# A change to a kernel

A Trainium2 kernel in raw Bass. Each change is traced through the code before it is run; then its result is given, and at the end why.

## The inputs

From the reference program:

~~~python
D_MODEL = 1024
BATCH = 1
SEQ = 512
DEPTH = 2
N_MIXERS = 2
N_SSM_LAYERS = (DEPTH + 1) // 2
N_ATT_LAYERS = DEPTH // 2
SSM_WIDTH = D_MODEL // 2
SSM_CH = 16
SSM_GROUPS = SSM_WIDTH // SSM_CH
SSM_STATE = 64
DT_MIN, DT_MAX = 1e-3, 1e-1
HEAD_DIM = 64
N_HEADS = D_MODEL // HEAD_DIM
N_KV_HEADS = N_HEADS // 4
KV_GROUP = N_HEADS // N_KV_HEADS
IDX_HEADS = max(4, D_MODEL // 128)
IDX_DIM = 64
TOPK_MAX = 256
Q_BLOCK = 128
ROPE_THETA = 10000.0
ATT_SPLITS = (N_HEADS * HEAD_DIM, N_KV_HEADS * HEAD_DIM, N_KV_HEADS * HEAD_DIM,
              IDX_HEADS * IDX_DIM, IDX_DIM, IDX_HEADS)
ATT_IN_COLS = sum(ATT_SPLITS)
D_FF = 4 * D_MODEL
NORM_EPS = 1e-6
DEPTH_2 = 1
GRID_W = 64
CTX_LEN = 256
A_HEADS = 8
A_KV_HEADS = 2
A_GROUP = A_HEADS // A_KV_HEADS
A_WIDTH = A_HEADS * HEAD_DIM
B_HEADS = 4
B_V_DIM = 2 * HEAD_DIM
B_WIDTH = B_HEADS * B_V_DIM
N_BRANCH = 2
A_Q_COLS = A_HEADS * HEAD_DIM
A_KV_COLS = A_KV_HEADS * HEAD_DIM
B_QK_COLS = B_HEADS * 2 * HEAD_DIM
def setup_inputs(seed=0):
    out = dict(first_inputs(seed))
    for name, value in second_inputs(seed + 1).items():
        if name != "x":
            out[name + "_2"] = value
    return out
def setup_inputs(seed=0):
    import zlib
    import numpy as np
    out = dict(_drawn_inputs(seed))
    spreads = {}
    factors = {'ssm_lam_re': 8.0,
     'ctx_2': 5.786,
     'b_ada_2': 4.837,
     'norm_attn_2': 8.0,
     'q_norm_a_2': 8.0,
     'k_norm_a_2': 8.0,
     'q_norm_b_2': 8.0,
     'k_norm_b_2': 8.0,
     'lambda_q1_2': 8.0,
     'lambda_k1_2': 8.0,
     'lambda_q2_2': 8.0,
     'lambda_k2_2': 8.0,
     'subln_b_2': 8.0,
     'norm_mlp_2': 4.029,
     'router_b_2': 8.0,
     'b_gate_2': 8.0,
     'b_up_2': 8.0,
     'b_down_2': 46.318}
    for name, (base, spread) in spreads.items():
        noise = np.random.default_rng([zlib.crc32(name.encode()), seed]).standard_normal(out[name].shape)
        drawn = base * np.exp(spread * noise) if base else spread * noise
        out[name] = __import__('jax').numpy.asarray(drawn.astype(out[name].dtype))
    for name, factor in factors.items():
        out[name] = (out[name] * factor).astype(out[name].dtype)
    return out
~~~

## The kernel

This version passes the check below. Parts that the changes do not touch are left out, as marked.

~~~python
import math
from contextlib import ExitStack
import numpy as np
import concourse.bass as bass
from concourse import mybir
F32 = mybir.dt.float32
F32R = mybir.dt.float32r
I32 = mybir.dt.int32
U32 = mybir.dt.uint32
ALU = mybir.AluOpType
ACT = mybir.ActivationFunctionType
AX = mybir.AxisListType
P = 128
D = 1024
DT = D // P
S = 512
# ... lines 17 to 19 left out
NB = 512
NSLOT = 3
CHUNK = 8 * NB
PIECE = CHUNK // 2
DFF = 4096
SSM_W = 512
WT = SSM_W // P
NJ = 16
SSM_CH = 16
RUN = 8
NRUN = S // RUN
HD = 64
# ... lines 32 to 49 left out
TWO_PI_HI, TWO_PI_MID = 6.28125, 0.0019350051879882812
TWO_PI_LO = float(2 * np.pi - 6.28125 - 0.0019350051879882812)
ROUND = 1.5 * 2.0 ** 23
PI_F = 3.1415925
# ... lines 54 to 60 left out
NCOLS = _n
# ... lines 62 to 76 left out
FIRST = {}
# ... lines 78 to 84 left out
class Count:
    def __init__(self, sem):
        self.sem, self.n = sem, 0
    def by(self, instruction):
        instruction.then_inc(self.sem, 1)
        self.n += 1
        return self.n
    def then_wait(self, engine, instruction):
        engine.wait_ge(self.sem, self.by(instruction))
# ... lines 94 to 109 left out
class Kernel:
    def __init__(self, nc, ctx, io):
        self.nc, self.ctx, self.io = nc, ctx, io
# ... lines 113 to 123 left out
        self.resid = sb("resid", ST * D)[:, :].rearrange("p (t d) -> p t d", t=ST)
        operand, (self.operand_r,) = sb_both("operand", DT * KEYS + 2 * D)
        self.operand = operand[:, :]
        self.turned = operand[:, 0:DT * KEYS].rearrange("p (k s) -> p k s", k=DT)
# ... lines 128 to 130 left out
        self.arena, self.arena_r = sb_both("arena", 9 * CHUNK, 9)
        self.ring = self.arena[:, 0:NSLOT * CHUNK].rearrange("p (n c) -> p n c", n=NSLOT)
        self.work = self.arena[:, (NSLOT + 1) * CHUNK:9 * CHUNK]
        self.small, (self.small_r,) = sb_both("small", 2304)
        self.cols = sb("cols", NCOLS)
# ... lines 136 to 142 left out
        self.decay, self.cos1, self.sin1, self.silu_c = (self.ssm_cols[:, NJ * i:NJ * (i + 1)] for i in range(4))
        self.head_gains = self.small[:, 2048:2304]
        self.neg_lam = self.stat[:, 63:64]
        self.psum = ctx.enter_context(nc.psum_tensor("banks", [P, 8, NB], F32))
        self.loaded = [self.sem(f"weights_in_slot{i}") for i in range(NSLOT)]
    def sem(self, name):
        self.stage_sems.append(self.nc.alloc_semaphore(name=name))
        return self.stage_sems[-1]
    def col(self, name, i=0, n=None):
        at, width = COLS[name]
        return self.cols[:, at + i:at + (i + n if n else width)]
    def cst(self, name):
        at, width = CONST[name]
        return self.const[:, at:at + width]
    def load_chunk(self, sp, n):
        if n < NDENSE:
            sp.dma_start(self.ring[:, n % NSLOT, 0:DENSE_USED[n]],
                         self.io["dense"][n, :, 0:DENSE_USED[n]]).then_inc(self.loaded[n % NSLOT], 16)
# ... lines 161 to 164 left out
    def chunk(self, pe, n, width):
        pe.wait_ge(self.loaded[n % NSLOT], 16 * (n // NSLOT + 1))
        return self.ring[:, n % NSLOT, 0:DENSE_USED[n]].rearrange("p (k n) -> p k n", n=width)
    def piece(self, n, m):
        at = slice((m % 2) * PIECE, (m % 2 + 1) * PIECE)
        slot = (n + m // 2) % NSLOT
        return self.ring[:, slot, at], self.arena_r[slot][:, at], self.arena_r[NSLOT][:, at]
    def split_high(self, act, n, m, used, done):
        chunk = n + m // 2
        act.wait_ge(self.loaded[chunk % NSLOT], 16 * (chunk // NSLOT + 1))
        if m >= 2:
            act.wait_ge(used, m - 1)
        raw, low, high = self.piece(n, m)
        self.nc.scalar.activation(high, raw, ACT.Copy).then_inc(done, 1)
    def split_low(self, n, m, done):
        raw, low, high = self.piece(n, m)
        self.nc.vector.tensor_tensor(low, raw, high.bitcast(F32), ALU.subtract).then_inc(done, 1)
    def parts(self, n, m, tiles):
        raw, low, high = self.piece(n, m)
        return [x.rearrange("p (k n) -> p k n", k=tiles) for x in (high, low)]
def exact_product(nc, out, left, right, start, stop):
# ... lines 186 to 206 stand in the diff
    rows = k.work[:, 16384:16384 + ST * D].rearrange("p (t d) -> p t d", t=ST)
    ssq, mean, root, rstd = (k.stat[:, 4 * i:4 * i + tiles] for i in range(4))
    names = ("squares", "mean", "root", "rstd", "rows", "transposed", "placed_act", "high", "low")
    squares, mean_ready, root_ready, rstd_ready, rows_ready, transposed, placed_act, high, low = (k.sem(f"{tag}_{n}") for n in names)
    n = tiles * P
    with nc.Block() as block:
        @block.scalar
        def _(act):
# ... lines 215 to 220 left out
            for d in range(DT if split else 0):
                act.wait_ge(transposed, d + 1)
                nc.scalar.activation(k.x_high[:, d, :], k.psum[:, d, :], ACT.Identity,
                                     scale=scale[:, d:d + 1]).then_inc(placed_act, 1)
            for d in range(1, 1 if split else DT, 2):
                act.wait_ge(transposed, d + 1)
                nc.scalar.activation(k.turned[:, d, at:at + n], k.psum[:, d, 0:n], ACT.Identity,
                                     scale=scale[:, d:d + 1],
# ... lines 229 to 255 left out
        def _(pe):
            for t in range(tiles):
                pe.wait_ge(rows_ready, t + 1)
                for d in range(DT):
                    i = nc.tensor.transpose(k.psum[:, d, t * P:(t + 1) * P], rows[:, t, d * P:(d + 1) * P], k.cst("ident"))
                    if t == tiles - 1:
                        i.then_inc(transposed, 1)
# ... lines 263 to 275 left out
        def _(sp):
            if normed:
                sp.dma_start(row_tile, row.partition_broadcast(P)).then_inc(row_in, 16)
            for c in range(chunks):
                sp.wait_ge(used, 2 * (c + 1))
                k.load_chunk(sp, chunk0 + c + NSLOT)
# ... lines 282 to 347 left out
def mlp_hidden(k, tag, chunk0):
# ... lines 349 to 352 left out
    high, low, used, product, clipped, squared = (k.sem(f"{tag}_{n}") for n in names)
# ... lines 354 to 356 left out
        def _(sp):
            for c in range(8):
                sp.wait_ge(product, 4 * (c + 1))
                k.load_chunk(sp, chunk0 + c + NSLOT)
# ... lines 361 to 394 left out
        def _(dve):
            for m in range(1, PIECES_W1):
                dve.wait_ge(high, m)
                k.split_low(chunk0, m, low)
        @block.gpsimd
        def _(pool):
            for n in range(32):
                pool.wait_ge(clipped, n + 1)
                nc.gpsimd.tensor_tensor(hidden[:, n, :], relu[:, n % 2, :], relu[:, n % 2, :],
                                        ALU.mult).then_inc(squared, 1)
# ... lines 405 to 419 stand in the diff
    sq = [misc[:, 896 + NJ * i:896 + NJ * (i + 1)] for i in range(3)]
# ... lines 421 to 427 stand in the diff
    pprod = [w[:, 10240 + 64 * n:10240 + 64 * (n + 1)] for n in range(4)]
    cos, sin = (k.small[:, 1024 * n:1024 * (n + 1)].rearrange("p (j s) -> p j s", j=NJ) for n in range(2))
# ... lines 430 to 438 stand in the diff
    octet = lambda x: x.rearrange("p (q i s) -> p q i s", q=4, i=2)
    rot = [octet(spare[:, 512 * n:512 * (n + 1)]) for n in range(4)]
    flat_in = [spare[:, 2048 + 512 * n:2048 + 512 * (n + 1)] for n in range(2)]
    flat_out = [spare[:, 3072 + 512 * n:3072 + 512 * (n + 1)] for n in range(2)]
    decay = [k.operand[:, 4096 + 512 * h:4096 + 512 * (h + 1)] for h in range(2)]
    state = [k.operand[:, 5120 + 1040 * n:5120 + 1040 * (n + 1)].rearrange("p (j s) -> p j s", j=NJ) for n in range(2)]
    by_half = lambda x, h: x.rearrange("p (i q) s -> p q i s", q=4)[:, :, 2 * h:2 * h + 2, :]
# ... lines 446 to 483 stand in the diff
                    pe.sem_inc(released, 1)
                if n >= 1:
                    pe.wait_ge(ada_copied, n)
                    for f in range(4):
                        col = 2 * (4 * ADA_ORDER[n - 1] + f)
                        i = nc.tensor.matmul(mod_psum[:, col:col + 2], mod_rows[:, f * P:(f + 1) * P], k.cst("sel"),
                                             start=True, stop=True)
                    i.then_inc(ada_turned, 1)
            def turn(i):
                for part in range(2):
                    pe.wait_ge(opened_g, 4 * i + 2 * part + 2)
                    for h in range(2):
                        if i:
                            pe.wait_ge(g_kept_dve if h else g_kept_act, 2 * (i - 1) + part + 1)
                        for d in range(4):
# ... lines 499 to 505 stand in the diff
                    for q in range(4):
                        t = nc.tensor.matmul(k.psum[32 * q:32 * q + 32, 7, 0:RUN * 32], open_g[i % 2][part][:, 0, q, :],
                                             grams[part][:, 4 * i + q, 0:RUN, :].rearrange("p d c -> p (d c)"),
                                             start=(part == 0), stop=(part == 1), tile_position=(0, 32 * q))
                t.then_inc(tap_product, 1)
            def gather(h):
                for i in (2 * h, 2 * h + 1):
                    for part in range(2):
                        at = 128 * (i % 2) + 64 * part
# ... lines 515 to 525 stand in the diff
            uw = k.chunk(pe, FIRST["ssm_in"], NB)
            for n in range(WT):
                for d in range(DT):
                    i = nc.tensor.matmul(k.psum[:, n, :], uw[:, d, n * P:(n + 1) * P], k.turned[:, d, 0:S],
                                         start=(d == 0), stop=(d == DT - 1))
# ... lines 531 to 558 stand in the diff
                                     start=(d == 0), stop=False)
            for i in range(WT):
                pe.wait_ge(states, 2 * (i // 2) + 2)
# ... lines 562 to 571 stand in the diff
                act.wait_ge(ada_done, n + 1)
                if n:
                    act.wait_ge(ada_turned, n)
                nc.scalar.activation(mod_rows, k.psum[:, 4 + n % 2, :], ACT.Copy).then_inc(ada_copied, 1)
            def open_up_g(i):
                for part, ready in enumerate((g_re, g_im)):
                    act.wait_ge(ready, i + 1)
                    if i >= 2:
                        act.wait_ge(tap_product, i - 1)
                    for g in range(2):
                        rows = slice(64 * g, 64 * g + 64)
                        nc.scalar.activation(open_g[i % 2][part][rows, :, :, 16 * g:16 * g + 16], gpart[2 * part][rows],
                                             ACT.Copy).then_inc(opened_g, 1)
            def open_up_h(i):
                for part, ready in enumerate((h_re, h_im)):
# ... lines 587 to 593 stand in the diff
                    act.wait_ge(g_turned, 4 * i + 2 * part + 1)
                    nc.scalar.activation(into[part][:, i, 0:4, :], k.psum[:, 2 * part, :].rearrange("p (d s) -> p d s", d=4),
                                         ACT.Copy).then_inc(g_kept_act, 1)
                act.wait_ge(tap_product, i + 1)
                for q in range(4):
# ... lines 599 to 635 stand in the diff
            own = Count(dve_done)
# ... lines 637 to 667 stand in the diff
            for out, x, y, op in (("fr", "re1", "im", ALU.add), ("fi", "im", "re1", ALU.subtract)):
                step(V.tensor_tensor(v["a"], v[x], lr, ALU.mult))
# ... lines 670 to 676 stand in the diff
            V.tensor_tensor(bprod[:, 1], raw[:, 1], fi, ALU.mult)
            V.tensor_tensor(bprod[:, 2], raw[:, 1], fr, ALU.mult)
            V.tensor_tensor(bprod[:, 3], raw[:, 0], fi, ALU.mult)
            V.memset(power[0][:, 0, :], 1.0)
            V.memset(power[1][:, 0, :], 0.0)
            V.tensor_copy(power[0][:, 1, :], v["re"])
            V.tensor_copy(power[1][:, 1, :], v["im"])
# ... lines 684 to 728 left out
            def keep(i):
                for part in range(2):
                    dve.wait_ge(g_turned, 4 * i + 2 * part + 2)
                    V.tensor_copy(into[part][:, i, 4:8, :], k.psum[:, 2 * part + 1, :].rearrange("p (d s) -> p d s", d=4)).then_inc(g_kept_dve, 1)
            for i in range(WT):
                four = slice(4 * i, 4 * i + 4)
                shape = [P, RUN, 4, SSM_CH]
                br, bi = (bbar[:, n, four, :].unsqueeze(1).broadcast_to(shape) for n in range(2))
# ... lines 737 to 755 stand in the diff
                i_re.then_inc(h_re, 1)
                dve.wait_ge(h_re, i + 1)
                V.tensor_tensor(hpart[2], cr, pi, ALU.mult)
                step(V.tensor_tensor(hpart[1], ci, pr, ALU.mult))
                V.scalar_tensor_tensor(out=hpart[2], in0=hpart[2], scalar=-1.0, in1=hpart[1], op0=ALU.mult,
                                       op1=ALU.subtract).then_inc(h_im, 1)
# ... lines 762 to 768 stand in the diff
                              mag8.rearrange("p (i q) -> p q i", q=4)[:, :, 2 * h:2 * h + 2].unsqueeze(3).broadcast_to([P, 4, 2, NRUN - 1]))
            for x in state:
                i = V.memset(x[:, :, 0:1], 0.0)
            step(i)
            for h in range(2):
                c, d = by_half(cos, h), by_half(sin, h)
                z = k.psum[:, 0:4, 0:256].rearrange("p q (i r s) -> p q i r s", i=2, r=2)
                zr, zi = z[:, :, :, 0, :], z[:, :, :, 1, :]
                dve.wait_ge(run_input, 4 * h + 4)
                if h:
                    dve.wait_ge(states, 2)
                V.tensor_tensor(rot[0], c, zr, ALU.mult).then_inc(run_read, 1)
                V.tensor_tensor(rot[1], d, zi, ALU.mult).then_inc(run_read, 1)
                V.tensor_tensor(rot[2], c, zi, ALU.mult).then_inc(run_read, 1)
                V.tensor_tensor(rot[3], d, zr, ALU.mult).then_inc(run_read, 1)
                dve.wait_ge(run_read, 4 * h + 4)
# ... lines 785 to 789 left out
                re, im = (octet(x) for x in flat_out)
# ... lines 791 to 794 left out
                V.tensor_tensor(by_half(state[0][:, :, 1:NRUN + 1], h), rot[0], rot[1], ALU.subtract).then_inc(states, 1)
                V.tensor_tensor(by_half(state[1][:, :, 1:NRUN + 1], h), rot[2], rot[3], ALU.add).then_inc(states, 1)
            dve.wait_ge(ada_turned, 12)
            nc.vector.tensor_tensor(k.mod[:, :].rearrange("p (c w) -> p c w", w=2),
                                    mod_psum.rearrange("p (c w) -> p c w", w=2),
                                    k.col("b_ada").unsqueeze(2).broadcast_to([P, N_MOD * DT, 2]), ALU.add).then_inc(mod_read, 1)
@stage
def ssm_gate(k):
    nc = k.nc
    y, z, gate, gated = (k.work[:, 2048 * i:2048 * (i + 1)].rearrange("p (n s) -> p n s", n=WT) for i in range(4))
    summed, gelu, product, opened = (k.sem(f"ssm_{n}") for n in ("summed", "gelu", "glu_product", "glu_opened"))
    g0 = FIRST["ssm_glu"]
    with nc.Block() as block:
        @block.vector
        def _(dve):
            for n in range(WT):
                nc.vector.scalar_tensor_tensor(out=y[:, n, :], in0=k.u[:, n, :], scalar=k.col("ssm_d", n, 1),
                                               in1=k.psum[:, 4 + n, :], op0=ALU.mult, op1=ALU.add).then_inc(summed, 1)
            for n in range(WT):
                dve.wait_ge(opened, n + 1)
                nc.vector.tensor_tensor(gated[:, n, :], z[:, n, :], gate[:, n, :], ALU.mult)
        @block.scalar
        def _(act):
            for n in range(WT):
                act.wait_ge(summed, n + 1)
                nc.scalar.activation(z[:, n, :], y[:, n, :], ACT.Gelu_apprx_tanh).then_inc(gelu, 1)
            for n in range(WT):
                act.wait_ge(product, n + 1)
                nc.scalar.activation(gate[:, n, :], k.psum[:, n, :], ACT.Sigmoid).then_inc(opened, 1)
        @block.tensor
        def _(pe):
            w = k.chunk(pe, g0, NB)
            pe.wait_ge(gelu, WT)
            for n in range(WT):
                for c in range(WT):
                    i = nc.tensor.matmul(k.psum[:, n, :], w[:, c, n * P:(n + 1) * P], z[:, c, :],
                                         start=(c == 0), stop=(c == WT - 1))
                i.then_inc(product, 1)
        @block.sync
        def _(sp):
            k.replace_chunks(sp, g0, 1, product, WT)
# ... lines 836 to 854 left out
def attention_project(k, a):
    nc = k.nc
    first = FIRST["att_in"]
# ... lines 858 to 862 left out
    high, low, used, product, staged, turned, placed, chain = (k.sem(f"att_{n}") for n in names)
# ... lines 864 to 866 left out
        slot, at = (first + m // 2) % NSLOT, slice((m % 2) * PIECE, (m % 2 + 1) * PIECE) if m < 8 else slice(0, DT * 72)
        return k.ring[:, slot, at], k.arena_r[slot][:, at], k.arena_r[NSLOT][:, (m % 2) * PIECE:(m % 2) * PIECE + at.stop - at.start]
    with nc.Block() as block:
        @block.sync
        def _(sp):
            for c in range(5):
                sp.wait_ge(used, min(2 * (c + 1), M))
                k.load_chunk(sp, first + c + NSLOT)
        @block.tensor
        def _(pe):
            def turn(n):
# ... lines 878 to 887 left out
            for g, (m, t) in enumerate(steps):
# ... lines 889 to 895 left out
                whole = m % 2 == 1 or m == 8
# ... lines 897 to 915 left out
        def _(act):
            def split_high(m):
                chunk = first + m // 2
# ... lines 919 to 921 left out
                raw, _, w_high = piece(m)
                nc.scalar.activation(w_high, raw, ACT.Copy).then_inc(high, 1)
            split_high(1)
            for n, (c, t) in enumerate(units):
# ... lines 926 to 931 left out
                nc.scalar.activation(a[name][:, f0:f0 + m, t * P:(t + 1) * P],
                                     k.psum[:, 4 + n % 2, 0:m * P].rearrange("p (f s) -> p f s", f=m), ACT.Copy,
                                     scale=HD ** -0.5 if name == "q" else 1.0).then_inc(placed, 1)
        @block.vector
        def _(dve):
            own, V = Count(chain), nc.vector
# ... lines 938 to 952 left out
            def split_low(m):
                raw, w_low, w_high = piece(m)
# ... lines 955 to 982 left out
def attention_select(k, a):
# ... lines 984 to 989 left out
    with nc.Block() as block:
        @block.tensor
        def _(pe):
            for n, (i, h) in enumerate(units):
                r, keys = HD * (h % 2), (i + 1) * P
                if n >= 4:
                    pe.wait_ge(clipped, n - 3)
                nc.tensor.matmul(k.psum[:, n % 4, 0:keys], a["qi"][r:r + HD, h // 2, i * P:(i + 1) * P],
                                 a["ki"][r:r + HD, 0, 0:keys], start=True, stop=True).then_inc(product, 1)
        @block.scalar
        def _(act):
            for n, (i, h) in enumerate(units):
                act.wait_ge(product, n + 1)
                if n >= 4:
                    act.wait_ge(summed, n - 3)
                nc.scalar.activation(relu[:, n % 4, 0:(i + 1) * P], k.psum[:, n % 4, 0:(i + 1) * P],
                                     ACT.Relu).then_inc(clipped, 1)
        @block.gpsimd
        def _(pool):
# ... lines 1009 to 1012 left out
            for i in range(1, ST):
                pool.wait_ge(summed, IH * i)
                own = score[:, i - 1, i * P:(i + 1) * P]
# ... lines 1016 to 1018 left out
        def _(dve):
            own, V = Count(chain), nc.vector
# ... lines 1021 to 1050 left out
def attention_heads(k, a):
# ... lines 1052 to 1059 left out
    score, masked, exped, inverse, scaled, turned, placed_even, placed_odd, product, kept = (k.sem(f"heads_{n}") for n in names)
# ... lines 1061 to 1157 left out
        def _(pool):
            for n, (i, g) in enumerate(units):
                for e in range(2):
                    pool.wait_ge(inverse, 2 * n + e + 1)
                    p = prob[:, 2 * (n % 3) + e, 0:(i + 1) * P]
                    nc.gpsimd.tensor_scalar(p, p, at(inv, n, e), 1.0, ALU.mult, ALU.mult).then_inc(scaled, 1)
# ... lines 1164 to 1170 left out
    at = take("qa", 0, 4, S)
    at = take("ka", at, 2, KEYS)
    at = take("qb", at, BH, S)
    at = take("kb", at, BH, KEYS)
    at = take("va", at, KT2, P)
    at = take("vb", at, KT2, BH * P)
    b["free"] = w[:, at:16384]
    at = take("ya", 16384, 4, S)
    at = take("yb", at, BH, S)
    return b
@stage
def modulation(k):
    nc = k.nc
    m = k.mod[:, :].rearrange("p (m d w) -> p m d w", m=N_MOD, w=2)
    scale = k.affine[:, :].rearrange("p (n d) -> p n d", n=6)
    diag = k.work[:, 0:2 * D].rearrange("p (g d) -> p g d", g=2)
    chain, prods, sums, exps, diags, rows = (k.sem(f"mod_{n}") for n in ("chain", "prods", "sums", "exps", "diags", "rows"))
# ... lines 1188 to 1190 left out
    with nc.Block() as block:
        @block.sync
        def _(sp):
            sp.dma_start(context, k.io["ctx"].rearrange("(t p) d -> p t d", p=P)).then_inc(context_in, 16)
            sp.dma_start(k.head_gains, k.io["rows"][8, 0:4 * HD].partition_broadcast(P)).then_inc(context_in, 16)
            sp.wait_ge(context_in, 32)
        @block.vector
        def _(dve):
            own, V = Count(chain), nc.vector
# ... lines 1200 to 1217 left out
        def _(pe):
            pe.wait_ge(prods, 1)
            nc.tensor.matmul(k.psum[:, 4, 0:2], k.cst("ones"), lam_prod, start=True, stop=True).then_inc(sums, 1)
            for g in range(2):
                for half in range(2):
                    pe.wait_ge(diags, DT * g + 4 * half + 4)
                    nc.tensor.matmul(k.psum[:, 2 * g + half, :], k.cst("ones"), diag[:, g, half * NB:(half + 1) * NB],
                                     start=True, stop=True).then_inc(rows, 1)
        @block.scalar
        def _(act):
            act.wait_ge(sums, 1)
            nc.scalar.activation(lam_exp, k.psum[:, 4, 0:2], ACT.Exp).then_inc(exps, 1)
# ... lines 1230 to 1233 left out
    first = FIRST["qa"]
# ... lines 1235 to 1242 left out
    raw = [free[:, 0], free[:, 1]]
# ... lines 1244 to 1252 left out
    product, copied, squared, meaned, rooted, staged_s, turned, placed, chain, v_copied = (k.sem(f"blend_{n}") for n in names)
# ... lines 1254 to 1258 left out
        def _(sp):
            for i, c in enumerate(order):
                sp.wait_ge(product, ends[c])
                k.load_chunk(sp, first + i + NSLOT)
# ... lines 1263 to 1377 left out
    spare = k.arena[:, NSLOT * CHUNK:(NSLOT + 1) * CHUNK]
# ... lines 1379 to 1475 left out
        def _(pool):
            for n in range(N):
                for e in range(2):
                    pool.wait_ge(inverse, 2 * n + e + 1)
                    nc.gpsimd.tensor_scalar(prob[n % 3][:, e, :], prob[n % 3][:, e, :], at(inv, n, e), 1.0,
                                            ALU.mult, ALU.mult).then_inc(scaled, 1)
# ... lines 1482 to 1572 left out
        def _(pool):
            for n in range(N):
                pool.wait_ge(inverse, 2 * n + 1)
                nc.gpsimd.tensor_scalar(prob[n % 3][:, 0, :], prob[n % 3][:, 0, :], at(inv, n, 0), 1.0,
                                        ALU.mult, ALU.mult).then_inc(scaled, 1)
# ... lines 1578 to 1585 left out
        def _(act):
            for h in range(BH):
                nc.scalar.activation(sq[:, h], b["yb"][:, h, :], ACT.Square).then_inc(squared, 1)
            for h in range(BH):
                act.wait_ge(meaned, h + 1)
                nc.scalar.activation(sq[:, h], sq[:, h], ACT.Sqrt).then_inc(rooted, 1)
        @block.tensor
        def _(pe):
            for h in range(BH):
                pe.wait_ge(squared, h + 1)
                nc.tensor.matmul(k.psum[:, h, :], k.cst("ones"), sq[:, h], start=True, stop=True).then_inc(summed, 1)
# ... lines 1597 to 1611 left out
    first = FIRST["ga"]
    tiles = lambda x, n: x.rearrange("p (f s) -> p f s", f=n)
    x_high, x_low = tiles(k.arena_r[4][:, :], 8), tiles(k.arena_r[5][:, :], 8)
    merged, part = tiles(k.work[:, 8192:12288], 8), tiles(k.work[:, 12288:16384], 8)
# ... lines 1616 to 1625 left out
        slot, at = chunk_of(m) % NSLOT, slice(PIECE, 2 * PIECE) if m % 3 == 1 else slice(0, PIECE)
# ... lines 1627 to 1629 left out
        def _(sp):
            for m in range(M):
                if m % 3:
                    sp.wait_ge(used, m + 1)
                    k.load_chunk(sp, chunk_of(m) + NSLOT)
# ... lines 1635 to 1714 left out
        def _(pool):
            for f in range(DT):
                half, ff = f // 4, f % 4
                pool.wait_ge(gated, 8 * half + ff + 5)
                nc.gpsimd.tensor_tensor(merged[:, f, :], part[:, ff], part[:, 4 + ff], ALU.add).then_inc(added, 1)
# ... lines 1720 to 1732 left out
    at = 2 * CHUNK
# ... lines 1734 to 1757 left out
    for name, rows in (("tokens_dram", S), ("routed", PAD_ROWS + P)):
# ... lines 1759 to 1763 left out
    role, part = q // 2, q % 2
# ... lines 1765 to 1768 left out
def route(k, e):
    nc = k.nc
    rows = [k.work[:, 11264 + D * t:11264 + D * (t + 1)] for t in range(3)] + [k.gate_rows[:, 0:D]]
    free = k.work[:, 8192:11264]
    NA = ST * NK
# ... lines 1774 to 1786 left out
    spare = take(NA * NE).rearrange("p (a e) -> p a e", a=NA)
# ... lines 1788 to 1792 left out
    part = take(3 * NE).rearrange("p (n e) -> p n e", n=3)
# ... lines 1794 to 1804 left out
        def _(sp):
            sp.dma_start(e["list"].rearrange("(a b) c -> a (b c)", a=P), k.io["pad_list"].rearrange("(a b) c -> a (b c)", a=P)).then_inc(list_ready, 16)
            for q in range(PIECES):
                load_expert_piece(k, e, sp, q, 0)
            for t in range(ST):
                sp.wait_ge(copied, 2 * t + 2)
                sp.dma_start(e["tokens_dram"][t * P:(t + 1) * P, :], rows[t]).then_inc(rows_out, 16)
            sp.wait_ge(rows_out, 16 * ST)
# ... lines 1813 to 1942 left out
def experts(k, e):
    nc = k.nc
    NP = NE + EXTRA
    plan, raw, low, high = e["plan"], e["raw"], e["low"], e["high"]
# ... lines 1947 to 2153 left out
    rows = k.arena[:, 0:ST * NK * D].rearrange("p (t n d) -> p t n d", t=ST, n=NK)
# ... lines 2155 to 2210 left out
        def _(pool):
            for t in range(ST):
                pool.wait_ge(summed, t + 1)
                nc.gpsimd.tensor_tensor(rows[:, t, 0, :], acc[:, t % 2], g_m, ALU.mult).then_inc(gated, 1)
def shape_constants():
    out = np.zeros((P, NCONST), np.float32)
    def put(name, a):
        at, width = CONST[name]
# ... lines 2219 to 2230 left out
    row, col = np.repeat(np.arange(S // grid_w), grid_w), np.tile(np.arange(grid_w), S // grid_w)
# ... lines 2232 to 2245 left out
def lay_out(inp):
    g = {n: np.asarray(a) for n, a in inp.items()}
    cols = np.zeros((P, NCOLS), np.float32)
    def put(name, a):
        at, width = COLS[name]
# ... lines 2251 to 2253 left out
    states = lambda a: a.reshape(NJ, P).T
# ... lines 2255 to 2277 left out
        at = FIRST[name]
# ... lines 2279 to 2304 left out
    rows = np.zeros((12, D), np.float32)
# ... lines 2306 to 2319 left out
_SHAPES = {
# ... lines 2321 to 2324 left out
}
def program(nc, io):
    with ExitStack() as ctx:
        k = Kernel(nc, ctx, io)
        k.stored = nc.alloc_semaphore(name="output_stored")
        gains, row = k.col("gains"), k.io["rows"]
# ... lines 2331 to 2339 stand in the diff
    lhs = mlp_hidden(k, "mlp0_hidden", FIRST["w1_0"])
    project_residual(k, "mlp0_out", FIRST["w2_0"], 8, lhs, row[3], True)
    norm_turned(k, "att_norm", k.resid, ST, 0, gain(4), None, True, FIRST["att_in"])
    a = attention_layout(k)
    attention_project(k, a)
    attention_select(k, a)
# ... lines 2346 to 2366 left out
def kernel(**inputs):
# ... lines 2368 to 2370 left out
    io = {n: nc.dram_tensor(f"in_{n}", s, F32, kind="ExternalInput").ap() for n, s in _SHAPES.items()}
    io["out"] = nc.dram_tensor("out_0", (S, D), F32, kind="ExternalOutput").ap()
# ... lines 2373 to 2376 left out
~~~

## The check

Each version is built for the chip and then run in the instruction-level simulator with its race detector on. The run must end, and the outputs must be finite and agree with the reference within bounds. A version can fail by a data race, a semaphore race, a deadlock, NaN or inf, wrong values, a read of memory that it has not written, or a refusal by the build. The simulator fills memory that was never written with NaN and refuses most reads of bytes that still belong to an earlier tile.

## Change 1, to the kernel above

~~~diff
--- before.py
+++ after.py
@@ -186,21 +186,75 @@
     nc.tensor.matmul(out, left[0], right[0], start=start, stop=False)
     nc.tensor.matmul(out, left[0], right[1], start=False, stop=False)
     return nc.tensor.matmul(out, left[1], right[0], start=False, stop=stop)
+def ssm_layout(k):
+    w, m = k.work, {}
+    m["grams"] = [w[:, 4608 * n:4608 * (n + 1)].rearrange("p (j d c) -> p j d c", j=NJ, d=RUN + 1) for n in range(2)]
+    m["spare"] = k.arena[:, NSLOT * CHUNK:(NSLOT + 1) * CHUNK]
+    m["misc"] = w[:, 19456:20480]
+    params = ("dt", "lr_dt", "angle", "turns", "whole", "rest", "sin_in", "cos_in", "re", "im", "re1", "a", "b", "den",
+              "inv_den", "fr", "fi", "c")
+    m["v"] = {n: m["misc"][:, NJ * i:NJ * (i + 1)] for i, n in enumerate(params)}
+    m["raw"] = k.operand[:, 6144:7168].rearrange("p (b j c) -> p b j c", b=4, j=NJ)
+    return m
 @stage
-def load_inputs(k):
-    nc, small_in = k.nc, k.sem("small_inputs_in")
+def load_inputs(k, m):
+    nc, v = k.nc, m["v"]
+    lr, li = k.col("lam_re"), k.col("lam_im")
+    mag, cos1, sin1 = k.decay, k.cos1, k.sin1
+    x_in, small_in, raw_in, silu_half, act_done, dve_done = (k.sem(n) for n in ("x_in", "small_inputs_in", "ssm_raw_in", "silu_half",
+                                                                                 "ssm_par_act", "ssm_par_dve"))
     with nc.Block() as block:
         @block.sync
         def _(sp):
-            sp.dma_start(k.resid, k.io["x"].rearrange("(t p) d -> p t d", p=P)).then_inc(small_in, 16)
-            sp.wait_ge(small_in, 48)
+            sp.dma_start(k.resid, k.io["x"].rearrange("(t p) d -> p t d", p=P)).then_inc(x_in, 16)
+            sp.dma_start(m["raw"], k.io["ssm_bc"].rearrange("p (b j c) -> p b j c", b=4, j=NJ)).then_inc(raw_in, 16)
+            sp.wait_ge(x_in, 16)
             for n in range(NSLOT):
                 k.load_chunk(sp, n)
+            sp.wait_ge(raw_in, 16)
+        @block.gpsimd
+        def _(pool):
+            nc.gpsimd.memset(m["spare"], 0.0)
+            for g in m["grams"]:
+                nc.gpsimd.memset(g, 0.0)
         @block.scalar
         def _(act):
+            act.dma_start(k.cols[:, :], k.io["cols"]).then_inc(small_in, 16)
             act.dma_start(k.const[:, :], k.io["consts"]).then_inc(small_in, 16)
-            act.dma_start(k.cols[:, :], k.io["cols"]).then_inc(small_in, 16)
-            act.wait_ge(small_in, 48)
+            act.wait_ge(small_in, 32)
+            nc.scalar.activation(k.silu_c, k.col("cond"), ACT.Sigmoid).then_inc(silu_half, 1)
+            nc.scalar.activation(v["dt"], k.col("log_dt"), ACT.Exp).then_inc(act_done, 1)
+            act.wait_ge(dve_done, 1)
+            nc.scalar.activation(mag, v["lr_dt"], ACT.Exp).then_inc(act_done, 1)
+            act.wait_ge(dve_done, 17)
+            nc.scalar.activation(sin1, v["sin_in"], ACT.Sin)
+            nc.scalar.activation(cos1, v["cos_in"], ACT.Sin)
+        @block.vector
+        def _(dve):
+            own = Count(dve_done)
+            V = nc.vector
+            def step(i):
+                own.then_wait(dve, i)
+            dve.wait_ge(small_in, 32)
+            dve.wait_ge(act_done, 1)
+            step(V.tensor_tensor(v["lr_dt"], lr, v["dt"], ALU.mult))
+            step(V.tensor_tensor(v["angle"], li, v["dt"], ALU.mult))
+            for out, quarter in (("sin_in", 0.0), ("cos_in", 0.25)):
+                step(V.tensor_scalar(v["turns"], v["angle"], 1.0 / (2 * np.pi), quarter, ALU.mult, ALU.add))
+                step(V.tensor_scalar(v["whole"], v["turns"], ROUND, None, ALU.add))
+                step(V.tensor_scalar(v["whole"], v["whole"], -ROUND, None, ALU.add))
+                step(V.scalar_tensor_tensor(out=v["rest"], in0=v["whole"], scalar=-TWO_PI_HI, in1=v["angle"],
+                                            op0=ALU.mult, op1=ALU.add))
+                step(V.scalar_tensor_tensor(out=v["rest"], in0=v["whole"], scalar=-TWO_PI_MID, in1=v["rest"],
+                                            op0=ALU.mult, op1=ALU.add))
+                step(V.scalar_tensor_tensor(out=v[out], in0=v["whole"], scalar=-TWO_PI_LO, in1=v["rest"],
+                                            op0=ALU.mult, op1=ALU.add))
+                if quarter:
+                    step(V.tensor_scalar(v[out], v[out], float(np.pi / 2), None, ALU.add))
+                step(V.tensor_scalar(v[out], v[out], PI_F, -PI_F, ALU.min, ALU.max))
+            assert own.n == 17
+            dve.wait_ge(silu_half, 1)
+            V.tensor_tensor(k.silu_c, k.silu_c, k.col("cond"), ALU.mult)
 @stage
 def norm_turned(k, tag, src, tiles, at, scale, shift=None, split=False, ahead=None):
     nc = k.nc
@@ -405,15 +459,11 @@
     return lambda ki: hidden[:, ki, :]
 ADA_ORDER = (0, 1, 3, 4, 2, 6, 7, 5, 9, 10, 8, 11)
 @stage
-def ssm_scan(k):
+def ssm_scan(k, m):
     nc = k.nc
     w = k.work
-    grams = [w[:, 4608 * n:4608 * (n + 1)].rearrange("p (j d c) -> p j d c", j=NJ, d=RUN + 1) for n in range(2)]
+    grams, spare, misc, v, raw = (m[n] for n in ("grams", "spare", "misc", "v", "raw"))
     into = [w[:, 9216 + 4096 * n:9216 + 4096 * (n + 1)].rearrange("p (i d s) -> p i d s", i=WT, d=RUN) for n in range(2)]
-    misc = w[:, 19456:20480]
-    params = ("dt", "lr_dt", "angle", "turns", "whole", "rest", "sin_in", "cos_in", "re", "im", "re1", "a", "b", "den",
-              "inv_den", "fr", "fi", "c")
-    v = {n: misc[:, NJ * i:NJ * (i + 1)] for i, n in enumerate(params)}
     power = [misc[:, 288 + 144 * n:288 + 144 * (n + 1)].rearrange("p (d j) -> p d j", j=NJ) for n in range(2)]
     step_c = [misc[:, 576 + 32 * i:576 + 32 * i + NJ] for i in range(10)]
     step_s = [misc[:, 576 + 32 * i + NJ:576 + 32 * i + 32] for i in range(10)]
@@ -421,7 +471,6 @@
     mag2, mag4, mag8 = (misc[:, 944 + NJ * i:944 + NJ * (i + 1)] for i in range(3))
     lr, li = k.col("lam_re"), k.col("lam_im")
     mag, cos1, sin1 = k.decay, k.cos1, k.sin1
-    raw = k.operand[:, 6144:7168].rearrange("p (b j c) -> p b j c", b=4, j=NJ)
     bbar = k.operand[:, 7168:7680].rearrange("p (b j c) -> p b j c", b=2, j=NJ)
     mod_rows = k.operand[:, 7680:8192]
     bprod = w[:, 9216:10240].rearrange("p (b j c) -> p b j c", b=4, j=NJ)
@@ -430,9 +479,8 @@
     grow = w[:, 9216:9728]
     wide = lambda x: x.rearrange("p (d q c) -> p d q c", d=RUN, q=4)
     gpart = [wide(w[:, at:at + 512]) for at in (12288, 12800, 16384, 16896)]
-    tall = lambda x: x.rearrange("p (q d c) -> p q d c", q=4, d=RUN + 1)
-    hpart = [tall(k.operand[:, 4096 + 576 * n:4096 + 576 * (n + 1)]) for n in range(3)]
-    spare = k.arena[:, NSLOT * CHUNK:(NSLOT + 1) * CHUNK]
+    hpart = [k.turned[:, first:first + 4, at:at + P].rearrange("p q (d c) -> p q d c", d=RUN)
+             for first, at in ((0, S), (0, S + P), (4, S))]
     open_g = [[spare[:, 2048 * b + 1024 * n:2048 * b + 1024 * (n + 1)].rearrange("p (d q c) -> p d q c", d=RUN, q=4)
                for n in range(2)] for b in range(2)]
     taps = k.operand[:, 0:4096].rearrange("p (i d c) -> p i d c", i=WT, d=RUN)
@@ -446,38 +494,32 @@
     in_runs = k.u.rearrange("p i (s t) -> p i s t", t=RUN)
     y_runs = k.psum[:, 4:8, :].rearrange("p i (s t) -> p i s t", t=RUN)
     mod_psum = k.psum[:, 6, 0:2 * N_MOD * DT]
-    names = ("raw_in", "act_done", "dve_done", "silu_half", "silu", "cleared", "released", "u_product", "u_copied", "ada_done", "ada_copied",
-             "ada_turned", "g_re", "g_im", "h_re", "h_im", "opened_g", "opened_h", "g_turned", "g_kept_act", "g_kept_dve",
+    names = ("dve_done", "cleared", "released", "u_product", "u_copied", "ada_done", "ada_copied", "ada_turned", "g_re", "g_im", "h_re", "h_im", "opened_g", "opened_h", "g_turned", "g_kept_act", "g_kept_dve",
              "tap_product", "tap_kept", "run_input", "run_read", "states", "mod_read", "zeroed", "y_done")
-    (raw_in, act_done, dve_done, silu_half, silu, cleared, released, u_product, u_copied, ada_done, ada_copied, ada_turned, g_re, g_im,
-     h_re, h_im, opened_g, opened_h, g_turned, g_kept_act, g_kept_dve, tap_product, tap_kept, run_input, run_read, states,
+    (dve_done, cleared, released, u_product, u_copied, ada_done, ada_copied, ada_turned, g_re, g_im, h_re, h_im, opened_g, opened_h, g_turned, g_kept_act, g_kept_dve, tap_product, tap_kept, run_input, run_read, states,
      mod_read, zeroed, y_done) = (k.sem(f"ssm_{n}") for n in names)
     ada0 = FIRST["ada"]
     chunk_order = [ada0, ada0 + 1, FIRST["ssm_in"]] + [ada0 + a for a in ADA_ORDER[2:]]
     with nc.Block() as block:
         @block.sync
         def _(sp):
-            sp.dma_start(raw, k.io["ssm_bc"].rearrange("p (b j c) -> p b j c", b=4, j=NJ)).then_inc(raw_in, 16)
             for n, c in enumerate(chunk_order):
                 sp.wait_ge(released, n + 1)
                 k.load_chunk(sp, c + NSLOT)
         @block.gpsimd
         def _(pool):
-            nc.gpsimd.memset(spare, 0.0).then_inc(zeroed, 1)
-            for g in grams:
-                nc.gpsimd.memset(g, 0.0).then_inc(zeroed, 1)
             pool.wait_ge(u_product, WT)
             nc.gpsimd.memset(taps, 0.0).then_inc(zeroed, 1)
         @block.tensor
         def _(pe):
             def ada(n):
                 if n < 12:
-                    m = k.chunk(pe, ada0 + ADA_ORDER[n], NB)
+                    aw = k.chunk(pe, ada0 + ADA_ORDER[n], NB)
                     if n >= 2:
                         pe.wait_ge(ada_copied, n - 1)
                     for d in range(DT):
                         q = d % 4
-                        i = nc.tensor.matmul(k.psum[32 * q:32 * q + 2, 4 + n % 2, :], k.silu_c[:, 2 * d:2 * d + 2], m[:, d, :],
+                        i = nc.tensor.matmul(k.psum[32 * q:32 * q + 2, 4 + n % 2, :], k.silu_c[:, 2 * d:2 * d + 2], aw[:, d, :],
                                              start=(d < 4), stop=(d >= 4), tile_position=(0, 32 * q))
                     i.then_inc(ada_done, 1)
                     pe.wait_ge(ada_done, n + 1)
@@ -499,7 +541,7 @@
                             t = nc.tensor.transpose(k.psum[:, 2 * part + h, d * P:(d + 1) * P],
                                                     open_g[i % 2][part][:, 4 * h + d, :, :].rearrange("p q c -> p (q c)"), k.cst("ident"))
                         t.then_inc(g_turned, 1)
-                pe.wait_ge(opened_h, 4 * i + 4)
+                pe.wait_ge(opened_h, 4 * i + 8)
                 if i:
                     pe.wait_ge(tap_kept, 4 * i)
                 for part in range(2):
@@ -515,11 +557,10 @@
                         for t in range(RUN):
                             for q in range(4):
                                 rows = slice(32 * q, 32 * q + 32)
-                                m = nc.tensor.matmul(k.psum[:, q, at:at + NRUN], into[part][rows, i, RUN - 1 - t, :],
+                                j = nc.tensor.matmul(k.psum[:, q, at:at + NRUN], into[part][rows, i, RUN - 1 - t, :],
                                                      in_runs[rows, i, :, t], start=(t == 0), stop=(t == RUN - 1))
                                 if i % 2 and part and t == RUN - 1:
-                                    m.then_inc(run_input, 1)
-            pe.wait_ge(silu, 1)
+                                    j.then_inc(run_input, 1)
             pe.wait_ge(cleared, 1)
             ada(0)
             ada(1)
@@ -531,28 +572,28 @@
                 i.then_inc(u_product, 1)
             pe.wait_ge(u_product, WT)
             pe.sem_inc(released, 1)
-            ada(2)
-            ada(3)
             pe.wait_ge(u_copied, WT)
             turn(0)
+            ada(2)
+            turn(1)
+            ada(3)
+            turn(2)
             ada(4)
-            turn(1)
             ada(5)
-            turn(2)
-            ada(6)
             turn(3)
             pe.wait_ge(g_kept_act, 8)
             pe.wait_ge(g_kept_dve, 8)
             gather(0)
+            ada(6)
             ada(7)
-            ada(8)
             pe.wait_ge(run_read, 4)
             gather(1)
-            for n in range(9, 13):
-                ada(n)
+            ada(8)
             pe.wait_ge(tap_kept, 16)
             for i in (3, 0, 1, 2):
                 if i == 0:
+                    for n in range(9, 13):
+                        ada(n)
                     pe.wait_ge(mod_read, 1)
                 for d in range(RUN):
                     nc.tensor.matmul(y_runs[:, i, :, d:RUN], taps[:, i, d, :], in_runs[:, i, :, 0:RUN - d],
@@ -562,10 +603,10 @@
                 for t in range(RUN):
                     for part in range(2):
                         for q in range(4):
-                            m = nc.tensor.matmul(y_runs[32 * q:32 * q + 32, i, :, t], grams[part][:, 4 * i + q, t + 1, :],
+                            j = nc.tensor.matmul(y_runs[32 * q:32 * q + 32, i, :, t], grams[part][:, 4 * i + q, t + 1, :],
                                                  state[part][:, 4 * i + q, 0:NRUN], start=False,
                                                  stop=(t == RUN - 1 and part == 1), tile_position=(0, 32 * q))
-                m.then_inc(y_done, 1)
+                j.then_inc(y_done, 1)
         @block.scalar
         def _(act):
             def copy_ada(n):
@@ -587,7 +628,7 @@
                     act.wait_ge(ready, i + 1)
                     for g in range(2):
                         rows = slice(64 * g, 64 * g + 64)
-                        nc.scalar.activation(grams[part][rows, 4 * i:4 * i + 4, :, 16 * g:16 * g + 16], hpart[2 * part][rows],
+                        nc.scalar.activation(grams[part][rows, 4 * i:4 * i + 4, 1:RUN + 1, 16 * g:16 * g + 16], hpart[2 * part][rows],
                                              ACT.Copy).then_inc(opened_h, 1)
             def keep(i):
                 for part in range(2):
@@ -599,37 +640,33 @@
                     rows = slice(32 * q, 32 * q + 32)
                     nc.scalar.activation(taps[rows, i, :, 32 * q:32 * q + 32],
                                          k.psum[rows, 7, 0:RUN * 32].rearrange("p (d c) -> p d c", d=RUN), ACT.Copy).then_inc(tap_kept, 1)
-            nc.scalar.activation(k.silu_c, k.col("cond"), ACT.Sigmoid).then_inc(silu_half, 1)
-            nc.scalar.activation(v["dt"], k.col("log_dt"), ACT.Exp).then_inc(act_done, 1)
-            act.wait_ge(dve_done, 1)
-            nc.scalar.activation(mag, v["lr_dt"], ACT.Exp).then_inc(act_done, 1)
-            act.wait_ge(dve_done, 17)
-            nc.scalar.activation(sin1, v["sin_in"], ACT.Sin).then_inc(act_done, 1)
-            nc.scalar.activation(cos1, v["cos_in"], ACT.Sin).then_inc(act_done, 1)
+            for part in range(2):
+                for g in range(2):
+                    rows = slice(64 * g, 64 * g + 64)
+                    nc.scalar.activation(grams[part][rows, :, 0, 16 * g:16 * g + 16], raw[rows, 2 + part], ACT.Copy,
+                                         scale=-1.0 if part else 1.0).then_inc(opened_h, 1)
             copy_ada(0)
             copy_ada(1)
             for n in range(WT):
                 act.wait_ge(u_product, n + 1)
                 nc.scalar.activation(k.u[:, n, :], k.psum[:, n, :], ACT.Copy).then_inc(u_copied, 1)
+                if n < 2:
+                    open_up_g(n)
+                    open_up_h(n)
+            act.wait_ge(zeroed, 1)
+            keep(0)
             copy_ada(2)
-            act.wait_ge(zeroed, 4)
-            open_up_g(0)
+            open_up_g(2)
+            keep(1)
             copy_ada(3)
-            open_up_h(0)
-            keep(0)
-            open_up_g(1)
+            open_up_h(2)
+            open_up_g(3)
+            keep(2)
             copy_ada(4)
-            open_up_h(1)
-            keep(1)
-            open_up_g(2)
             copy_ada(5)
-            open_up_h(2)
-            keep(2)
-            open_up_g(3)
-            copy_ada(6)
             open_up_h(3)
             keep(3)
-            for n in range(7, 12):
+            for n in range(6, 12):
                 copy_ada(n)
         @block.vector
         def _(dve):
@@ -637,31 +674,11 @@
             V = nc.vector
             def step(i):
                 own.then_wait(dve, i)
-            dve.wait_ge(act_done, 1)
-            step(V.tensor_tensor(v["lr_dt"], lr, v["dt"], ALU.mult))
-            step(V.tensor_tensor(v["angle"], li, v["dt"], ALU.mult))
-            for out, quarter in (("sin_in", 0.0), ("cos_in", 0.25)):
-                step(V.tensor_scalar(v["turns"], v["angle"], 1.0 / (2 * np.pi), quarter, ALU.mult, ALU.add))
-                step(V.tensor_scalar(v["whole"], v["turns"], ROUND, None, ALU.add))
-                step(V.tensor_scalar(v["whole"], v["whole"], -ROUND, None, ALU.add))
-                step(V.scalar_tensor_tensor(out=v["rest"], in0=v["whole"], scalar=-TWO_PI_HI, in1=v["angle"],
-                                            op0=ALU.mult, op1=ALU.add))
-                step(V.scalar_tensor_tensor(out=v["rest"], in0=v["whole"], scalar=-TWO_PI_MID, in1=v["rest"],
-                                            op0=ALU.mult, op1=ALU.add))
-                step(V.scalar_tensor_tensor(out=v[out], in0=v["whole"], scalar=-TWO_PI_LO, in1=v["rest"],
-                                            op0=ALU.mult, op1=ALU.add))
-                if quarter:
-                    step(V.tensor_scalar(v[out], v[out], float(np.pi / 2), None, ALU.add))
-                step(V.tensor_scalar(v[out], v[out], PI_F, -PI_F, ALU.min, ALU.max))
-            assert own.n == 17
             V.memset(k.psum[:, 4:6, :], 0.0).then_inc(cleared, 1)
-            dve.wait_ge(silu_half, 1)
-            V.tensor_tensor(k.silu_c, k.silu_c, k.col("cond"), ALU.mult).then_inc(silu, 1)
             step(V.tensor_tensor(v["a"], lr, lr, ALU.mult))
             step(V.tensor_tensor(v["b"], li, li, ALU.mult))
             step(V.tensor_tensor(v["den"], v["a"], v["b"], ALU.add))
             step(V.reciprocal(v["inv_den"], v["den"]))
-            dve.wait_ge(act_done, 4)
             step(V.tensor_tensor(v["re"], mag, cos1, ALU.mult))
             step(V.tensor_tensor(v["im"], mag, sin1, ALU.mult))
             step(V.tensor_scalar(v["re1"], v["re"], -1.0, None, ALU.add))
@@ -670,7 +687,6 @@
                 step(V.tensor_tensor(v["b"], v[y], li, ALU.mult))
                 step(V.tensor_tensor(v["c"], v["a"], v["b"], op))
                 step(V.tensor_tensor(v[out], v["c"], v["inv_den"], ALU.mult))
-            dve.wait_ge(raw_in, 16)
             fr = v["fr"].unsqueeze(2).broadcast_to([P, NJ, SSM_CH])
             fi = v["fi"].unsqueeze(2).broadcast_to([P, NJ, SSM_CH])
             V.tensor_tensor(bprod[:, 0], raw[:, 0], fr, ALU.mult)
@@ -737,19 +753,18 @@
                 pr, pi = (x[:, 0:RUN, four].unsqueeze(3).broadcast_to(shape) for x in power)
                 if i:
                     dve.wait_ge(opened_g, 4 * i)
+                    dve.wait_ge(g_im, i)
                 V.tensor_tensor(gpart[0], br, pr, ALU.mult)
                 step(V.tensor_tensor(gpart[1], bi, pi, ALU.mult))
                 V.tensor_tensor(gpart[0], gpart[0], gpart[1], ALU.subtract).then_inc(g_re, 1)
                 V.tensor_tensor(gpart[2], br, pi, ALU.mult)
                 step(V.tensor_tensor(gpart[3], bi, pr, ALU.mult))
                 V.tensor_tensor(gpart[2], gpart[2], gpart[3], ALU.add).then_inc(g_im, 1)
-                shape = [P, 4, RUN + 1, SSM_CH]
+                shape = [P, 4, RUN, SSM_CH]
                 cr, ci = (raw[:, 2 + n, four, :].unsqueeze(2).broadcast_to(shape) for n in range(2))
-                pr, pi = (x[:, :, four].rearrange("p d j -> p j d").unsqueeze(3).broadcast_to(shape) for x in power)
+                pr, pi = (x[:, 1:RUN + 1, four].rearrange("p d j -> p j d").unsqueeze(3).broadcast_to(shape) for x in power)
                 if i:
-                    dve.wait_ge(opened_h, 4 * i)
-                else:
-                    dve.wait_ge(u_product, WT)
+                    dve.wait_ge(opened_h, 4 * i + 4)
                 V.tensor_tensor(hpart[0], cr, pr, ALU.mult)
                 step(V.tensor_tensor(hpart[1], ci, pi, ALU.mult))
                 i_re = V.tensor_tensor(hpart[0], hpart[0], hpart[1], ALU.subtract)
@@ -762,7 +777,8 @@
                 if i:
                     keep(i - 1)
             keep(3)
-            dve.wait_ge(opened_h, 16)
+            dve.wait_ge(opened_h, 20)
+            dve.wait_ge(u_product, WT)
             for h in range(2):
                 V.memset(octet(decay[h])[:, :, :, 0:1], 0.0)
                 V.tensor_copy(octet(decay[h])[:, :, :, 1:NRUN],
@@ -2331,9 +2347,10 @@
         gain = lambda n: gains[:, n * DT:(n + 1) * DT]
         stages(k, gain, row)
 def stages(k, gain, row):
-    load_inputs(k)
+    m = ssm_layout(k)
+    load_inputs(k, m)
     norm_turned(k, "ssm_norm", k.resid, ST, 0, gain(0))
-    ssm_scan(k)
+    ssm_scan(k, m)
     lhs = ssm_gate(k)
     project_residual(k, "ssm_out", FIRST["ssm_out"], 1, lhs, row[1], True)
     norm_turned(k, "mlp0_norm", k.resid, ST, 0, gain(2), None, True, FIRST["w1_0"])
~~~

### Trace

**1. The hunks in order.**
- `ssm_layout(k)`: new. It makes views `grams` (work 0:9216), `spare` (arena slot 3), `misc` (work 19456:20480), `v`, and `raw` (operand 6144:7168).
- `load_inputs`: takes the `raw` DMA, the memsets of `spare` and `grams`, the silu, and the dt/decay/sin/cos chain. New semaphores are `x_in`, `ssm_raw_in`, `silu_half`, `ssm_par_act` and `ssm_par_dve`.
- `ssm_scan` head: takes `m`. `hpart` moves from operand 4096+ to `k.turned[:, first:first + 4, at:at + P]`, with RUN instead of RUN+1 powers.
- Semaphores `raw_in`, `act_done`, `silu_half` and `silu` go. Pool keeps only the `taps` memset.
- PE: `m` is renamed, the opened_h wait becomes `4 * i + 8`, and the order of `ada` and `turn` changes.
- ACT: grams plane d=0 is copied from `raw`; `open_up_g` and `open_up_h` for 0 and 1 move between the u copies; `zeroed` is now 1.
- DVE: the parameter chain is removed, a `g_im` wait is added, the opened_h wait becomes `4 * i + 4`, and the first-trip `u_product` wait moves to before `decay`.
- `stages`: passes `m`.

**2. `load_inputs`: is each operand there before its read?** ACT waits `small_in, 32` for its two DMAs, and DVE waits the same. `act_done` 1 orders `v["dt"]`, and `dve_done` 1 orders `lr_dt` before the Exp into `mag`. The DVE count is 2, then 7 steps for sin_in (9), then 8 for cos_in (17). That matches `assert own.n == 17` and ACT's wait. The in-place silu multiply waits `silu_half, 1`. The chunks go to ring slots 0 to 2, while the Pool memset covers slot 3 and grams at work 0:9216, which are disjoint. SP waits `raw_in, 16` before the block ends.

**3. What survives `norm_turned`?** Its `rows` are work 16384 onward, ST*D = 4096 columns, so up to 20480. They overwrite `misc`. The later stage reads `mag`, `cos1` and `sin1`, which sit in `ssm_cols`. It rewrites `v["a"]`, `v["b"]`, `v["den"]`, `v["re"]` and `v["im"]` before reading them. No old `v` is read. `grams` is below 16384. `raw` starts at 6144, at the end of `turned` if KEYS is 768. The row-tile address is in omitted lines.

**4. Plane d=0 of grams.** Formerly `power[0][:,0]` = 1 and `power[1][:,0]` = 0, which gave C real, and minus C imaginary. The new copy of `raw[rows, 2 + part]` with scale -1.0 for part 1 gives the same. It makes 2 × 2 = 4 increments, then 4 per i. So i=0 completes at 8, i=3 at 20. PE's `4 * i + 8`, DVE's `4 * i + 4` and the final 20 agree.

**5. Deadlock in the new order?** PE does ada 0, ada 1, u, then `turn(0)`, which needs `u_copied` 4 and opened_h 8. ACT supplies both before `keep(0)`, given g_re, g_im, h_re and h_im from DVE for i=0 and 1. For i=1 DVE waits opened_g 4 and opened_h 8, both from ACT's n=0 trip. DVE then does `keep(0)` from `g_turned`, then i=2. ACT's `copy_ada(2)` follows PE's `ada(2)`, after `turn(0)`. `turn(1)` needs tap_kept 4, from ACT's `keep(0)`. `turn(2)` needs opened_h 16, from `open_up_h(2)`, which comes after `copy_ada(3)`, and `ada(3)` precedes `turn(2)`. `turn(3)` follows `ada(4)` and `ada(5)` and ACT's matching copies. No cycle shows.

**6. Where is the new `hpart`?** `turned` is operand 0:DT*KEYS with row KEYS. The slice `S + P` to `S + 2P` needs KEYS at least 768. `raw` at 6144 and `mod_rows` ending at 8192 both fit 8*768 + 2048 = 8192. The line defining KEYS is omitted, but with 768:
- `hpart[0]` is at 512:640, 1280:1408, 2048:2176, 2816:2944.
- `hpart[1]` is at 640:768, 1408:1536, 2176:2304, 2944:3072.
- `hpart[2]` is at 3584:3712, 4352:4480, 5120:5248, 5888:6016.

These are columns that PE's `k.turned[:, d, 0:S]` does not read, so starting before `u_product` is safe against that read.

**7. Who else uses those bytes?** `taps = k.operand[:, 0:4096]` is an unchanged context line. Does `taps` miss the gaps? It does not: its d stride is 128 and its i stride 1024, so 512:640 is `taps[:, 0, 4, :]`, 1280:1408 is `taps[:, 1, 2, :]`, and 3584:3712 is `taps[:, 3, 4, :]`. All of `hpart[0]` and `hpart[1]` and the first row of `hpart[2]` lie inside `taps`. A larger KEYS would still leave the first row, 512:768, inside.

**8. Is the Pool memset ordered with DVE?** Pool runs `pool.wait_ge(u_product, WT)` and then `memset(taps, 0.0).then_inc(zeroed, 1)`. `u_product` comes from PE, whose u matmuls wait on the weights, `cleared` and the ada handshakes, never on `h_re` or `h_im`. DVE at i=0 executes `V.tensor_tensor(hpart[0], cr, pr, ALU.mult)` with no wait on `u_product` or `zeroed`; the removed `else: dve.wait_ge(u_product, WT)` was its only link to u. So Pool's write of operand 512:640 and DVE's write of it are unordered. ACT waits `zeroed, 1` only after its u loop, so `open_up_h(0)` and `open_up_h(1)` read these bytes unordered with the memset too. The architecture page of the Trainium skill says engines run in parallel unless a semaphore stands between them.

**9. Does a later trip escape?** At i=2 DVE has passed `keep(0)`, hence `u_copied` 4, but still no wait on `zeroed`. Meanwhile ACT's `keep(0)` writes `taps[rows, 0, :, 32q:32q+32]`, covering 512:640, after `tap_product` 1. DVE's i=2 writes of `hpart[0]` wait on opened_g 8 and opened_h 12, both met before ACT's `keep(0)`. Those are unordered as well. At i=3 opened_h 16 comes after ACT's `keep(0)` and `keep(1)`, so ordered writes of `hpart` destroy tap values for i=0 and 1, and the off-diagonal zeros with them. Finite wrong taps would follow on any schedule, read by `taps[:, i, d, :]` in the final products.

**10. Remaining places.** The added `dve.wait_ge(g_im, i)` orders reuse of `gpart[2]`. The wait for opened_h 20 ahead of `decay` covers its memset against ACT's reads of `hpart[2]`. `turn(0)` waits `u_copied, WT` before writing banks 0 to 3. In the final loop `mod_read` is awaited after ada 9 to 12, and DVE's `ada_turned, 12` follows those.

**11. Weighing.** The overlap of `hpart` with `taps` is the fault. The first unordered pair is DVE's i=0 or i=1 `hpart` writes, or ACT's reads of them, against Pool's memset. The missing order holds whatever the timing, and it comes before the corrupted taps reach any output. A data race report is forecast, with wrong values ranked second.

Verdict before the run: it fails with a data race (chance of passing: 3 in 100).

### Result

The version failed with a data race.

~~~text
RaceCondition: Single-core race (core 0)
WRITE(operand) without proper synchronization with prior op READ(operand) which is DVE instruction #173, but this WRITE is only synchronized with DVE instructions through #35.
Prior Instruction I-1553 : DVE TensorScalarPtr wait:S[ssm_dve_done]>=71 out=[dt.float32@operand_set+3584:[[8192, 128], [768, 4], [1, 128]]] in=[dt.float32@operand_set+3584:[[8192, 128], [768, 4], [1, 128]], -1, dt.float32@operand_set+640:[[8192, 128], [768, 4], [1, 128]]] op0=AluOpType.mult reverse0=False op1=AluOpType.subtract reverse1=False apply_transpose=False is_tensor_scalar_addr=False is_scalar_tensor_tensor=True is_tensor_tensor_scan=False negate_second_output=False  update:S[ssm_h_im]++1
Current Instruction I-285 :  PL Memset wait:S[ssm_u_product]>=4 out=[dt.float32@operand_set:[[8192, 128], [1, 4096]]] mode=Const constant=0  update:S[ssm_zeroed]++1
~~~

## Trying a fix

Step 8 found this. The current instruction is Pool's memset of `taps`, operand 0:4096, behind `ssm_u_product` 4 only. The prior one is DVE's last `hpart[2]` operation of a trip, which reads operand 640 and 3584. Step 9's later overwriting of kept taps needs curing too.

~~~diff
--- before.py
+++ after.py
@@ -480,6 +480,8 @@
     wide = lambda x: x.rearrange("p (d q c) -> p d q c", d=RUN, q=4)
     gpart = [wide(w[:, at:at + 512]) for at in (12288, 12800, 16384, 16896)]
-    hpart = [k.turned[:, first:first + 4, at:at + P].rearrange("p q (d c) -> p q d c", d=RUN)
-             for first, at in ((0, S), (0, S + P), (4, S))]
+    hparts = [[k.turned[:, first:first + 4, at:at + P].rearrange("p q (d c) -> p q d c", d=RUN)
+               for first, at in ((0, S), (0, S + P), (4, S))],
+              [k.operand[:, 4096 + 512 * n:4096 + 512 * (n + 1)].rearrange("p (q d c) -> p q d c", q=4, d=RUN)
+               for n in range(3)]]
     open_g = [[spare[:, 2048 * b + 1024 * n:2048 * b + 1024 * (n + 1)].rearrange("p (d q c) -> p d q c", d=RUN, q=4)
                for n in range(2)] for b in range(2)]
@@ -510,4 +512,5 @@
         def _(pool):
             pool.wait_ge(u_product, WT)
+            pool.wait_ge(opened_h, 12)
             nc.gpsimd.memset(taps, 0.0).then_inc(zeroed, 1)
         @block.tensor
@@ -629,5 +632,5 @@
                     for g in range(2):
                         rows = slice(64 * g, 64 * g + 64)
-                        nc.scalar.activation(grams[part][rows, 4 * i:4 * i + 4, 1:RUN + 1, 16 * g:16 * g + 16], hpart[2 * part][rows],
+                        nc.scalar.activation(grams[part][rows, 4 * i:4 * i + 4, 1:RUN + 1, 16 * g:16 * g + 16], hparts[i // 2][2 * part][rows],
                                              ACT.Copy).then_inc(opened_h, 1)
             def keep(i):
@@ -766,4 +769,5 @@
                 if i:
                     dve.wait_ge(opened_h, 4 * i + 4)
+                hpart = hparts[i // 2]
                 V.tensor_tensor(hpart[0], cr, pr, ALU.mult)
                 step(V.tensor_tensor(hpart[1], ci, pi, ALU.mult))
~~~

Trips 0 and 1 keep the gaps, and `opened_h` 12 puts their last reads before the memset. Trips 2 and 3 use operand 4096:5632, outside `taps`, after `keep(0)` has waited for PE work behind the u product. ACT issues its twelve increments before it waits for `zeroed`, so no cycle appears. `decay` still waits for `opened_h` 20. The main risk is a second fault in left-out lines, such as scratch of `norm_turned` over the early `raw` or `grams`. Chance of passing: 79 in 100.

The patched version passed the check.

The run confirms that the waits and spans suffice in the simulator; the patched version was not run on a chip. The patch cures both the race and the later overwriting of taps, and keeps the early start of h. It gives up the overlap of Pool's memset with the h work of trips 0 and 1. No run tested the move to operand 4096:5632 and `opened_h` 12 separately.

## Why change 1 failed

The rule, from the message and the Trainium skill's architecture page, is that engines run in parallel unless a semaphore orders them, so two engines' accesses to the same bytes need an order wherever one of them writes. Before the change `hpart` began at operand 4096, just past `taps`, so Pool's clearing needed no order against it. A chip would be harmed: the memset may zero `hpart` before ACT copies it, and later trips overwrite finished taps (not run).

The trace in hindsight. Steps 6 to 8 decided it and hold. The step of 768 in the message settles the KEYS value that step 6 had to assume because its line is omitted. Step 11 named DVE's writes or ACT's reads as the first pair; the message names a DVE read of the same bytes, in the instruction that sets `h_im`. Step 9's overwriting of finished taps at i=3 follows from the printed order but was not run by itself; the patched version lacks it, since from trip 2 its `hpart` lies outside operand 0:4096. Steps 3 and 5 partly rest on left-out lines. The failure did not settle them; the patched version's pass shows no fault there.

To carry over. When scratch moves into columns that seem free beside one view of a buffer, compute its byte ranges against every other view of that buffer, here `taps` over `turned`, and check which semaphore orders each engine's writes there, above all where the change drops a wait.
